# A change to a kernel

A Trainium2 kernel in Tile. Each change is traced through the code before it is run; then its result is given, and at the end why.

## The inputs

From the reference program:

~~~python
D_MODEL = 1024
BATCH = 1
SEQ = 256
DEPTH = 2
MLA_HEADS = 8
MLA_Q_RANK = 512
MLA_KV_RANK = 256
MLA_NOPE = 128
MLA_ROPE = 64
MLA_V = 128
ROPE_THETA = 10000.0
Q_BLOCK = 128
NSA_HEADS = 16
NSA_GROUPS = 4
NSA_DK = 96
NSA_DV = 64
CMP_LEN = 32
CMP_STRIDE = 16
SEL_BLOCK = 64
SEL_TOPN = 16
WINDOW = 512
NSA_Q_BLOCK = 64
N_BRANCH = 3
FORCE = 1e6
REL_BUCKETS = 32
REL_MAX_DIST = 128
D_FF = 2816
N_EXPERTS = 8
TOP_K = 2
D_FF_EXPERT = 3584
MOE_BLOCK = 256
LN_EPS = 1e-5
RMS_EPS = 1e-6
kernel_name = 'hybrid_mla_nsa_deepnorm_moe'
~~~

The reference program's inputs, by name, type and shape:

~~~text
x: float32 [1, 256, 1024]
mla_w_in: float32 [1, 1024, 832]
mla_q_norm: float32 [1, 512]
mla_w_q_up: float32 [1, 512, 1536]
mla_kv_norm: float32 [1, 256]
mla_w_kv_up: float32 [1, 256, 2048]
mla_w_out: float32 [1, 1024, 1024]
nsa_w_in: float32 [1, 1024, 3504]
nsa_cmp_pe_k: float32 [1, 32, 96]
nsa_cmp_w1_k: float32 [1, 32, 96, 96]
nsa_cmp_w2_k: float32 [1, 96, 96]
nsa_cmp_pe_v: float32 [1, 32, 64]
nsa_cmp_w1_v: float32 [1, 32, 64, 64]
nsa_cmp_w2_v: float32 [1, 64, 64]
nsa_w_out: float32 [1, 1024, 1024]
rel_bias: float32 [32, 16]
ffn_w_gate: float32 [1, 1024, 2816]
ffn_w_up: float32 [1, 1024, 2816]
ffn_w_down: float32 [1, 2816, 1024]
moe_w_router: float32 [1, 1024, 8]
moe_w_gate: float32 [1, 8, 1024, 3584]
moe_w_up: float32 [1, 8, 1024, 3584]
moe_w_down: float32 [1, 8, 3584, 1024]
ln_mix_g: float32 [2, 1024]
ln_mix_b: float32 [2, 1024]
ln_ffn_g: float32 [2, 1024]
ln_ffn_b: float32 [2, 1024]
~~~

## The kernel

This version passes the check below. Parts that the changes do not touch are left out, as marked.

~~~python
import math
from collections import deque
from contextlib import ExitStack
import concourse.bass as bass
import concourse.tile as tile
from concourse import mybir
F32 = mybir.dt.float32
F32R = mybir.dt.float32r
I32 = mybir.dt.int32
AF = mybir.ActivationFunctionType
ALU = mybir.AluOpType
AX = mybir.AxisListType
D = 1024
NEG = -1e30
ALPHA = math.sqrt(2.0)
LN_EPS = 1e-5
RMS_EPS = 1e-6
# ... lines 18 to 24 stand in the diff
    ctx = ExitStack()
    ctx.enter_context(tc.manual_schedule(engines={mybir.EngineType.PE}))
    man = ctx.enter_context(ExitStack())
    man.enter_context(tc.manual_schedule(engines={mybir.EngineType.DVE, mybir.EngineType.Activation, mybir.EngineType.Pool}))
    cp = ctx.enter_context(tc.tile_pool(name="const", bufs=1))
    st = ctx.enter_context(tc.tile_pool(name="stream", bufs=1))
    xp = ctx.enter_context(tc.tile_pool(name="xs", bufs=1))
    xo = ctx.enter_context(tc.tile_pool(name="xo", bufs=1))
    ps = ctx.enter_context(tc.tile_pool(name="ps", bufs=1, space=bass.MemoryType.PSUM))
    dp = ctx.enter_context(tc.tile_pool(name="dram", bufs=1, space=bass.MemoryType.DRAM))
    uid = [0]
    def nm(p):
        uid[0] += 1
        return f"{p}{uid[0]}"
    def f(ap):
        return ap.bitcast(F32)
    def pA():
        return ps.tile([128, 512], F32, tag="A", bufs=4, name=nm("pa"))
    def pB():
        return ps.tile([128, 512], F32, tag="B", bufs=2, name=nm("pb"))
    def pT():
        return ps.tile([128, 512], F32, tag="T", bufs=2, name=nm("pt"))
    HL, NR = 5, 5
    def slot(pool_, tag, bufs=1):
        return lambda: pool_.tile([128, 2048], F32, tag=tag, bufs=bufs, name=nm("raw"))
    s_raw = slot(st, "raw", NR)
    cyc = deque([s_raw])
    def load(src, shape, where=None):
        n = 1
        for s in shape:
            n *= s
        assert n <= 2048
# ... lines 57 to 80 left out
    def flush(n=99):
        for _ in range(min(n, len(los))):
            los.popleft()()
    free = deque(range(HL))
    def ring_half(z, n, dt=F32R):
        return st.tile([128, 1024], dt, tag=f"{z}{n}", bufs=1, name=nm(z))
    def split_half(raw, i, own=None, later=False, done=None, n_=None):
# ... lines 88 to 91 left out
        else:
            if n_ is None:
                free.rotate(-1)
                n_ = free[-1]
            hi, lo = ring_half("whi", n_), ring_half("wlo", n_)
        src = r[i]
        act.copy(hi[:, :h], src)
        def rest():
            (pool if later == "pool" else dve).tensor_tensor(lo[:, :h], src, f(hi[:, :h]), op=ALU.subtract)
            if done:
                done()
        los.append(rest)
        if later is not True:
            flush()
# ... lines 106 to 109 left out
        def w(k, c0=0, c1=None):
            return tuple(t[:, k % (na // 2), c0:nb if c1 is None else c1] for t in parts[k // (na // 2)])
# ... lines 112 to 114 left out
    class Chunk:
        def __init__(self, key, src, shape, uses, own, auto):
            self.key, self.src, self.shape, self.own, self.auto = key, src, shape, own, auto
            self.where, self.prev = None, []
            self.uses = [uses, uses]
            self.raw, self.parts, self.blocked = None, [None, None], own is not None
            self.whole = [False, False]
            self.plain, self.n = False, len(plan)
    cur = [0]
    plan, chunks, halves, ring, nload, last_in = [], {}, deque(), deque(), [0], {}
    places = {"raw": s_raw, "four": lambda: four()}
    for z in ("xna", "xnb", "lng", "xTh", "xTl"):
        places[z] = slot(xp, z)
    for z in ("s1", "s2", "x3Th", "x3Tl"):
        places[z] = lambda z=z: slot(ep, z)()
    places["xe"] = slot(xo, "xe", 2)
    for z in ("whi", "wlo"):
        places[z] = lambda z=z: ring_half(z, given[0], F32)
    def add(key, src, shape, uses, own=None, auto=True, where="raw", plain=False):
        c = Chunk(key, src, shape, uses, own, auto)
        c.plain = plain
        for z in dict.fromkeys(where) if isinstance(where, list) else [where]:
            q = last_in.setdefault(z, [])
            m = {"raw": NR, "four": 99, "xe": 2}.get(z, 1)
            if len(q) >= m:
                c.prev.append(q[-m])
            q.append(c)
        c.where = [places[z] for z in where] if isinstance(where, list) else places[where]
        plan.append(c)
        chunks[key] = c
        if not plain:
            halves.extend([(c, 0), (c, 1)])
    def fetch(c):
        assert all(z.whole[1] for z in c.prev), c.key
        c.raw = load(c.src() if callable(c.src) else c.src, c.shape, c.where)
    def loads():
        while nload[0] < len(plan):
            c = plan[nload[0]]
            if c.auto:
                if not all(z.whole[1] for z in c.prev):
# ... lines 155 to 157 left out
    def pump(n=1, later=False):
        for _ in range(n):
            if not halves:
                return
            c, i = halves[0]
            if c.raw is None or c.blocked or c.n > cur[0] + 5 and c.key[0][0] == "m" and len(c.key) > 3:
                return
            if c.own is None:
                if not free:
                    if ring[0][0].uses[ring[0][1]] > 0:
                        return
                    free.append(ring.popleft()[2])
                    if len(free) + len(ring) > ring_n[0]:
                        given.append(free.pop())
                        continue
                n_ = free.popleft()
                ring.append((c, i, n_))
            elif i == 0:
                c.own = c.own()
            halves.popleft()
            def done(c=c, i=i):
                c.whole[i] = True
                loads()
            c.parts[i] = split_half(c.raw, i, c.own, later, done, None if c.own else n_)
    def raw_of(*key):
        c = chunks[key]
        cur[0] = c.n
        assert c.plain and c.raw is not None, key
# ... lines 186 to 190 left out
    def used(*key):
        chunks[key].uses, chunks[key].whole = [0, 0], [True, True]
        loads()
    def get(*key):
# ... lines 195 to 197 left out
        def w(k, c0=0, c1=None):
            i = k // (na // 2)
            while c.parts[i] is None:
                m = len(halves)
                pump()
                assert len(halves) < m, (key, k, halves[0][0].key, ring[0][0].key if ring else None)
            if not c.whole[i]:
                flush()
            c.uses[i] -= 1
            assert c.uses[i] >= 0, key
            return tuple(t[:, k % (na // 2), c0:nb if c1 is None else c1] for t in c.parts[i])
        return w
    ring_n, given = [HL], []
    auto = [True]
    def mm3(o, l, r, first, last):
        lh, ll = l
        rh, rl = r
        pe.matmul(o, lh, rh, start=first, stop=False)
        pe.matmul(o, lh, rl, start=False, stop=False)
        pe.matmul(o, ll, rh, start=False, stop=last)
        if auto[0]:
            pump()
# ... lines 220 to 225 left out
    def fill(n):
        for _ in range(min(n, len(fq))):
            fq.popleft()()
# ... lines 229 to 246 left out
    def own_e():
        return [xo.tile([128, 2048], F32R, tag="xe", bufs=2, name=nm("woe")) for _ in range(2)]
    def own_m():
        return [ep.tile([128, 2048], F32R, tag=z, bufs=1, name=nm("wom")) for z in ("y", "s2")]
    for i in range(4):
        add(("win", i), wi[:, 2 * i:2 * i + 2, :], (2, 832), 7, where="raw" if i else ["xnb", "xe"])
# ... lines 253 to 262 left out
        add(("d", i), *rows(a["ffn_w_down"][0], i), 4, own)
    add_gu(0, own_f)
    add_gu(1, own_f)
    for i in range(2, NP):
        add_gu(i)
        add_d(i - 2, own_f if i == NP - 1 else None)
    add_d(NP - 2, own_f)
    add_d(NP - 1)
    add(("vs",), wn[:, :, 2560:2816], (8, 256), 8)
    for i in range(2):
        add(("vg", i), wn[:, 4 * i:4 * i + 4, 3200:3504], (4, 304), 4, None if i else own_e)
    ctile = {}
    cols = [("kc", 1536, 3), ("vc", 1920, 2), ("nq0", 0, 3), ("ks", 2176, 3), ("kw", 2816, 3)]
    cols += [(f"nq{g}", 384 * g, 3) for g in range(1, 4)]
    cols = [(k, c, c0 + 128 * c) for k, c0, n in cols for c in range(n)]
    for i in range(0, len(cols), 2):
        for j, (k, c, c0) in enumerate(cols[i:i + 2]):
            ctile[k, c] = i // 2, j
        add(("ct", i // 2), [wn[:, :, c0:c0 + 128] for _, _, c0 in cols[i:i + 2]], (16, 128), 8)
    if len(cols) % 2:
        c = plan[-1]
        c.uses[1], c.whole[1] = 0, True
        halves.pop()
    for kp in range(4):
        add(("no", kp), *rows(a["nsa_w_out"][0], kp), 4, own_x if kp == 1 else None,
            where=["xnb", "lng", "raw", "raw"][kp])
    order = [0]
    def widths(e):
        if e == 0:
# ... lines 292 to 298 stand in the diff
    def moe_src(key):
        k, e, j, i = key[:4]
        c0, wd = widths(e)[j]
        w = a[{"mg": "moe_w_gate", "mu": "moe_w_up", "md": "moe_w_down"}[k]][0]
        w = w[0] if e == 0 else w[bass.ds(order[e], 1)][0]
        if k == "md":
            if key[4:]:
                return w[c0:c0 + 512, i * 512:(i + 1) * 512].rearrange("(k p) n -> p k n", p=128)
            r0 = c0 + i * 256
            return w[r0:r0 + 256, :].rearrange("(k p) n -> p k n", p=128)
        m = 2 if wd == 1024 else 4
        return w.rearrange("(k p) n -> p k n", p=128)[:, m * i:m * i + m, c0:c0 + wd]
    def moe_keys():
        prev = None
        for e in range(E):
            for j, (c0, wd) in enumerate(widths(e)):
                for k in ("mg", "mu"):
                    yield from ((k, e, j, i) for i in range(wd // 256))
                if prev:
                    m = widths(prev[0])[prev[1]][1] // 256
                    yield from (("md", *prev, i) for i in ((0, 2, 1, 3) if m == 4 and prev[0] in PLAIN else range(m)))
                prev = e, j
        yield from (("md", *prev, i, 1) for i in range(2))
    first = [["four"] * 2] * 4 + ["raw"] * 5 + ["s1", "xe", "xTh", "xTl", "xna", "xe", "s2", "x3Tl", ["whi", "wlo"]]
    then = ["raw"] * 5 + ["s1", "xTh", "xTl", "xna", "s2", "x3Tl", ["whi", "wlo"]]
    keys = list(moe_keys())
    seq = first + then * 4 + (then + ["x3Th"]) * 30
    for n, key in enumerate(keys):
        where = seq[n]
        if n == len(keys) - 1 and not isinstance(where, list):
            where = seq[n + 1] if isinstance(seq[n + 1], list) else seq[n:n + 2]
        add(key, lambda key=key: moe_src(key), moe_shape(key), 4 if n < 4 else 2, own_m if n == 0 else None, auto=n >= len(first), where=where,
            plain=is_plain(key))
# ... lines 332 to 362 left out
    def evac2(hi, lo, src, hv=None):
        act.copy(hi, src)
        dve.tensor_tensor(lo, src, f(hi), op=ALU.subtract)
    def transpose_x(xn, xT, t, kk, bank=None):
        p = (bank or pT)()
        for i in range(4):
            k = 4 * kk + i
            pe.transpose(p[:, i * 128:(i + 1) * 128], xn[:, t, k * 128:(k + 1) * 128], ident)
        evac2(*(z[:, 4 * kk:4 * kk + 4, t * 128:(t + 1) * 128] for z in xT), p.rearrange("p (k n) -> p k n", k=4))
    def rpow(o, i):
        pool.tensor_tensor(o, i, nhalf.to_broadcast(list(i.shape)) if i.shape[-1] > 1 else nhalf, op=ALU.pow)
    H = [slice(0, 512), slice(512, 1024)]
# ... lines 375 to 378 left out
    def ln_square(sm, r, hf, scr):
        if hf == 0:
            dve.tensor_scalar(sm[:, 2:3], sm[:, 0:1], -2.0 / D, None, op0=ALU.mult)
        act.activation(scr, r[:, H[hf]], AF.Square, bias=sm[:, 2:3], accum_out=sm[:, 3 + hf:4 + hf])
# ... lines 383 to 385 left out
    def ln_rstd(sm):
        dve.tensor_scalar(sm[:, 7:8], sm[:, 3:4], sm[:, 4:5], 1.0 / D, op0=ALU.add, op1=ALU.mult)
        dve.tensor_scalar(sm[:, 7:8], sm[:, 7:8], sm[:, 6:7], LN_EPS, op0=ALU.subtract, op1=ALU.add)
        rpow(sm[:, 8:9], sm[:, 7:8])
    def ln_gain(sm, r, z, g, hf):
        dve.scalar_tensor_tensor(z[:, H[hf]], r[:, H[hf]], sm[:, 5:6], g[:, H[hf]], op0=ALU.add, op1=ALU.mult)
    def ln_out(sm, z, b, hf):
        dve.scalar_tensor_tensor(z[:, H[hf]], z[:, H[hf]], sm[:, 8:9], b[:, H[hf]], op0=ALU.mult, op1=ALU.add)
    def ln_tile(xr, hsrc, xn, t, g, b):
        r = xn[:, t, :]
        sm = ln_sums()
        def s1():
            scr = ln_scr()
            for i, c in enumerate(H):
# ... lines 400 to 414 left out
    for kk in range(2):
        for t in range(2):
            transpose_x(x0, xT, t, kk, pT if kk else pA)
        pump(1)
# ... lines 419 to 430 left out
    pump(2)
# ... lines 432 to 435 left out
    for j in (6, 0, 1, 2, 3, 4, 5):
        for k in (6, 7):
            latent(j, k)
        if j == 6:
            act.copy(krl, krp[:64, :256])
# ... lines 441 to 444 left out
        dve.scalar_tensor_tensor(lT[1][:, j, :], p, gq[:, j:j + 1], f(lT[0][:, j, :]), op0=ALU.mult, op1=ALU.subtract)
# ... lines 446 to 448 left out
    pump(3)
# ... lines 450 to 455 left out
    def q_rope(t):
# ... lines 457 to 459 left out
        pqr.append(p)
# ... lines 461 to 486 left out
    def rope_kT():
# ... lines 488 to 490 left out
        act.copy(krT, p[:, :256])
# ... lines 492 to 503 left out
    def rope_qT(t):
# ... lines 505 to 507 left out
        act.copy(qrT[:, :, t * 128:(t + 1) * 128], p.rearrange("p (c n) -> p c n", c=4))
# ... lines 509 to 538 left out
    act.copy(kr, p[:, :128].rearrange("p (t n) -> p t n", t=2))
# ... lines 540 to 549 left out
    pump(2)
# ... lines 551 to 554 left out
    act.copy(rbc, p.rearrange("p (q n) -> p q n", q=2))
    pq.append(go(1))
# ... lines 557 to 564 left out
    pump(2)
# ... lines 566 to 569 left out
    pump(2)
    g_ln, b_ln = bc_load(a["ln_mix_g"][0], a["ln_mix_b"][0])
    oT = tuple(xo.tile([128, 8, 256], F32R, tag="xe", bufs=2, name=nm("oT")) for _ in range(2))
# ... lines 573 to 598 left out
    def att_t(h):
        sm_, _ = aS.pop(h)
# ... lines 601 to 604 left out
        act.copy(pt_, p[:, :384])
        aS[h, 1] = pt_
    def att_v(h):
        pt_ = aS.pop((h, 1))
# ... lines 609 to 612 left out
    def accum(acc, t, w, lhs, kp, nk, kks=(0, 1)):
        if acc[t] is None:
            acc[t] = [pA(), pA()]
        for kk in kks:
            k = 2 * kp + kk
            for hf in range(2):
                mm3(acc[t][hf], lhs(k, t * 128, t * 128 + 128), w(kk, hf * 512, hf * 512 + 512), k == 0, k == nk - 1)
    acc = [None, None]
    def cut(pair):
        return lambda k, c0, c1: (pair[0][:, k, c0:c1], pair[1][:, k, c0:c1])
    def wo(t, kp, kks=(0, 1)):
        accum(acc, t, get("mo", kp), cut(oT), kp, 8, kks)
# ... lines 625 to 631 left out
    for h in range(8):
# ... lines 633 to 637 left out
        pump(2)
# ... lines 639 to 653 left out
    pump(2)
    wo(0, 3)
    L = [ln_tile(x0, acc[t], x1, t, g_ln, b_ln) for t in range(2)]
    now(L[0])
    wo(1, 2)
    pump(2, 'pool')
# ... lines 660 to 673 left out
    pump(1)
    now(L[1][2:])
    pump(1)
# ... lines 677 to 688 left out
    def nat_h(i, t):
        p = pn.pop((i, t))
# ... lines 691 to 694 left out
    def nat_T(i):
        hT = h_tiles()
        for t in range(2):
# ... lines 698 to 700 left out
            evac2(*(z[:, :, t * 128:(t + 1) * 128] for z in hT), p[:, :256].rearrange("p (c n) -> p c n", c=2))
        return hT
# ... lines 703 to 727 left out
    def ffn_gu(i):
        hT = h_tiles()
# ... lines 730 to 735 left out
        for c in range(2):
# ... lines 737 to 741 left out
            evac2(hT[0][:, c, :], hT[1][:, c, :], hh)
        return hT
    acc = [None, None]
    hTs = {}
    def dn(t, i):
        accum(acc, t, get("d", i), lambda k, c0, c1: tuple(z[:, k % 2, c0:c1] for z in hTs[i]), i, FF // 128)
    hTs[0] = nat_T(0)
    for i in range(2, NP):
# ... lines 750 to 755 left out
        if i == 4:
            p = pT()
            pe.matmul(p[:16, :384], rb, ohb, start=True, stop=True)
            act.copy(bv, p[:16, :384])
# ... lines 760 to 767 left out
    pump(5)
    L = [ln_tile(x1, acc[t], x2, t, g_ln, b_ln) for t in range(2)]
# ... lines 770 to 773 left out
    def dn_last(kk):
        accum(acc, 1, get("d", NP - 1), lambda k, c0, c1: tuple(z[:, k % 2, c0:c1] for z in hTs[NP - 1]), NP - 1,
              FF // 128, (kk,))
    dn_last(0)
    pump(1)
# ... lines 779 to 789 left out
    tp = ctx.enter_context(tc.tile_pool(name="four", bufs=1))
    def four(dt=F32):
        return tp.tile([128, 1024], dt, tag="four", bufs=4, name=nm("four"))
# ... lines 793 to 806 left out
    def t_tile(key, c, p, ks=range(8)):
# ... lines 808 to 810 left out
    def heads_T(key, put, scale=None, eng=None):
        S = {}
        def go(c, q):
# ... lines 814 to 818 left out
            while q == 3 and b < 128:
                h, ro = divmod(c * 128 + b, 96)
                n_ = min(96 - ro, 128 - b, {0: 128, 32: 32, 64: 64, 96: 32}[b], {0: 128, 32: 32, 64: 64}[ro])
                if eng is act or eng is None and c != 1:
                    act.activation(put(h)[ro:ro + n_, :], p[b:b + n_, :256], AF.Copy, scale=scale or 1.0)
                else:
                    dve.tensor_copy(put(h)[ro:ro + n_, :], p[b:b + n_, :256])
                b += n_
# ... lines 827 to 868 left out
    act.copy(wrs[:, :, 0:8], wr)
    dve.tensor_tensor(wrs[:, :, 8:16], wr, f(wrs[:, :, 0:8]), op=ALU.subtract)
# ... lines 871 to 878 left out
    act.copy(pek, p[:96, :32])
    act.copy(pev, p[:64, 32:64])
    w1k = [four()[:96, :768].rearrange("p (l e) -> p l e", l=8) for _ in range(4)]
# ... lines 882 to 895 left out
    def cmp_x(srcT, pe_t, dd, nc_):
        nl_ = 32 // nc_
        X = ce.tile([128, nl_, 4, 15], F32, name=nm("X"))
        for c in range(nc_):
            for g in range(4):
                base = srcT[:, g, :]
                win = bass.AP(tensor=base.tensor, offset=base.offset + c, ap=[base.ap[0], [nc_, nl_], [16, 15]])
# ... lines 903 to 905 left out
    def cmp_hidden(X, w1, dd, nc_, dst):
# ... lines 907 to 914 left out
        act.copy(h, p[:dd, :60])
# ... lines 916 to 940 left out
    act.copy(kcmpT[:, :, :15], p[:96, :60].rearrange("p (g n) -> p g n", g=4))
    T = [four().rearrange("p (h n) -> p h n", h=4) for _ in range(4)]
# ... lines 943 to 960 left out
    def cmp_s(g):
# ... lines 962 to 973 left out
        dve.tensor_tensor(s8, s8, m0[:, :, None].to_broadcast([128, 8, 16]), op=ALU.subtract)
        act.activation(s8, s8, AF.Exp)
        cS[g] = s, m
    def cmp_d(g):
        s, m = cS.pop(g)
# ... lines 979 to 988 left out
    def cmp_t(g):
# ... lines 990 to 993 left out
        act.copy(aC[g], p[:, :256])
# ... lines 995 to 1008 left out
    for i in range(4):
        act.copy(vcmp[32 * i:32 * i + 32, :, i, :], p[32 * i:32 * i + 32, :256].rearrange("p (g n) -> p g n", g=4))
# ... lines 1011 to 1019 left out
        m = lp.tile([128, 4], F32, tag="nm", bufs=4, name=nm("nm"))
# ... lines 1021 to 1033 left out
    def nsa_t(t, sm, eng):
# ... lines 1035 to 1040 left out
        (dve.tensor_copy if eng is dve else act.copy)(sT[:, :nb * 128], p[:, :nb * 128])
        return sT
    O, late = {}, []
    def nsa_v(g, i, t, sTs):
# ... lines 1045 to 1055 left out
        if i == 3:
            late.append((g, t))
    def nsa_o(g, t):
        k0 = 2 * (g % 2)
        evac2(*(z[:, k0:k0 + 2, t * 128:(t + 1) * 128] for z in oT[g // 2]),
              O.pop((g, t))[:, :256].rearrange("p (c n) -> p c n", c=2))
    def xe_tile(dt=F32R):
        return xo.tile([128, 2048], dt, tag="xe", bufs=2, name=nm("xe"))
    oT = []
    for _ in range(2):
        x = xe_tile()
        oT.append(tuple(z.rearrange("p (c n) -> p c n", c=4) for z in (x[:, :1024], x[:, 1024:])))
    acc = [None, None]
    def wo(t, kp, kks=(0, 1)):
        accum(acc, t, get("no", kp), lambda k, c0, c1: tuple(z[:, k % 4, c0:c1] for z in oT[k // 4]), kp, 8, kks)
# ... lines 1071 to 1075 left out
    for n in range(NS + LT):
        if n < NS:
            g, i, t = steps[n]
            if n % 8 == 0:
# ... lines 1080 to 1084 left out
                else:
                    chunks["no", 1].blocked = False
                    fq.extend([lambda t=t, kp=kp, kk=kk: wo(t, kp, (kk,)) for t, kp in ((0, 0), (0, 1), (0, 2))
                               for kk in range(2)])
# ... lines 1089 to 1091 left out
        if n in (0, 1, 5, 8, 11, 15, 16, 18, 19, 20, 21, 23, 24, 25, 26, 27, 28, 30, 31, 32, 33, 34, 35):
            pump(1, True)
# ... lines 1094 to 1105 left out
        if 0 <= n - LS < NS:
            aT[n - LS] = nsa_t(steps[n - LS][2], aS.pop(n - LS), dve if n in (1, 2, 4, 9, 10, 12, 17, 18, 20, 25, 26, 28, 33, 34, 36) else act)
        while late:
            nsa_o(*late.pop(0))
        if 0 <= n - LT < NS and (n - LT) % 2:
            nsa_v(*steps[n - LT], [aT.pop(n - LT - 1), aT.pop(n - LT)])
        flush()
    fill(99)
    while late:
        nsa_o(*late.pop(0))
    wo(1, 0, (0,))
    pump(2)
# ... lines 1118 to 1121 left out
    ep = el.enter_context(tc.tile_pool(name="moe", bufs=1))
# ... lines 1123 to 1125 left out
    def wmoe(*key):
        if key in chunks and any(chunks[key].uses):
            return get(*key)
        return wload(moe_src(key), moe_shape(key))
    pre(0, 1, 4, 5, 6, 7, 8, 9)
    chunks["mg", 0, 0, 0].blocked = False
    pump(1)
    pump(1, "pool")
    pump(1, True)
# ... lines 1135 to 1137 left out
    x3T = (ep.tile([128, 8, 256], F32R, tag="x3Th", name="x3Th"), ep.tile([128, 8, 256], F32R, tag="x3Tl", name="x3Tl"))
    lg = ep.tile([128, 2, 8], F32, name="lg")
    lgT = ep.tile([128, 2, 128], F32, tag="hTp", bufs=2, name="lgT").rearrange("p a b -> p (a b)")[:16]
    two = ep.tile([16, 8], F32, name="two")
    dve.tensor_tensor(two, ident[:16, 0:8], ident[:16, 8:16], op=ALU.add)
    sel = ep.tile([128, 2, 8], F32, name="sel")
    choice = ep.tile([128, 6, 8], F32, name="choice")
    posm, coef = choice[:, 0:2], choice[:, 2:4]
    cs = ep.tile([128, 2, 2], F32, name="cs")
    cmp = ep.tile([128, 2, 128], F32, tag="hTp", bufs=2, name="cmp")
    cmp = [cmp[:, i].rearrange("p (t e f) -> p t e f", t=2, e=8) for i in range(2)]
    L = [ln_tile(x2, acc[t], x3, t, g_ln, b_ln) for t in range(2)]
    now(L[0])
    flush()
# ... lines 1152 to 1154 left out
    pump(1, "pool")
# ... lines 1156 to 1160 left out
    pump(1, "pool")
# ... lines 1162 to 1170 left out
    def logits():
# ... lines 1172 to 1178 left out
        act.copy(lgT, q)
    def logits_T():
        p = pT()
        for t in range(2):
            pe.matmul(p[:, t * 8:t * 8 + 8], lgT[:, t * 128:t * 128 + 128], two, start=True, stop=True)
        dve.tensor_copy(lg, p[:, :16].rearrange("p (t e) -> p t e", t=2))
    def choose():
# ... lines 1186 to 1195 left out
        dve.tensor_tensor(coef, lg, cs[:, 0, :, None].to_broadcast([128, 2, 8]), op=ALU.subtract)
# ... lines 1197 to 1206 left out
    ordered = ep.tile([128, 6, 8], F32, name="ordered")
    most = ordered[0:1, 0, 0:1]
    ordi = ep.tile([1, 24], I32, name="ordi")
    fold = ep.tile([128, 8], F32, name="fold")
    upper = ep.tile([128, 128], F32, name="upper")
    dve.tensor_scalar(upper, iota[:, :128], 64.0, -64.0, op0=ALU.is_ge, op1=ALU.mult)
    shift = ep.tile([128, 64], F32R, name="shift")
    act.copy(shift, ident[:, 64:128])
    cnti = ep.tile([1, 2], I32, name="cnti")
# ... lines 1216 to 1230 left out
    def arrange():
        w = four()
        key, rank = w[:, 0:8], w[:, 8:16]
        gt, at = (w[:, i:i + 64].rearrange("p (a b) -> p a b", a=8) for i in (64, 128))
        z = w[:, 256:640].rearrange("p (q a b) -> p q a b", q=6, a=8)
        dve.scalar_tensor_tensor(key, cnt, 8.0, tie, op0=ALU.mult, op1=ALU.add)
# ... lines 1237 to 1239 left out
        dve.tensor_tensor(at, rank[:, None, :].to_broadcast([128, 8, 8]),
                          turn[:, :, None].to_broadcast([128, 8, 8]), op=ALU.is_equal)
        dve.tensor_tensor(z, choice[:, :, None, :].to_broadcast([128, 6, 8, 8]),
                          at[:, None].to_broadcast([128, 6, 8, 8]), op=ALU.mult)
        dve.tensor_reduce(ordered, z, axis=AX.X, op=ALU.add)
        dve.tensor_scalar(fold, ordered[:, 4], 64.5, None, op0=ALU.is_lt)
        dve.tensor_tensor(key[0:1], fold[0:1], power[0:1], op=ALU.mult)
        dve.tensor_reduce(rank[0:1, 0:1], key[0:1], axis=AX.X, op=ALU.add)
        dve.tensor_copy(ordi[:, :16].rearrange("p (a b) -> p a b", a=2), ordered[0:1, 4:6])
        dve.tensor_copy(ordi[:, 16:17], rank[0:1, 0:1])
        by[0] = ordered
        val = nc.values_load_multi_w_load_instructions
        order.extend(val(ordi[0:1, 9:16], engines=[mybir.EngineType.SP], min_val=0, max_val=7)[1])
    def small_ones():
        return nc.values_load_multi_w_load_instructions(ordi[0:1, 16:17], engines=[mybir.EngineType.PE], min_val=0,
                                                        max_val=255)[1][0]
    def dense(p, t, w, kh):
        for k in range(4):
            kk = 4 * kh + k
            mm3(p, sl(x3T, slice(None), kk, slice(t * 128, t * 128 + 128)), w(k), kk == 0, kk == 7)
    def gather(e, base):
        G = {"n": None, "plain": e in PLAIN and base == 0}
        def onehot():
            oh = ep.tile([128, 2, 128], F32R, tag="oh", bufs=2, name=nm("oh"))
            ohT = ep.tile([128, 2, 128], F32R, tag="ohT", bufs=2, name=nm("ohT"))
            slot_of = iota[:, base:base + 128]
            if base == 0:
                slot_of = ep.tile([128, 128], F32, tag="slot", bufs=1, name=nm("slot"))
                dve.scalar_tensor_tensor(slot_of, upper, fold[:, e:e + 1], iota[:, :128], op0=ALU.mult, op1=ALU.add)
# ... lines 1269 to 1275 stand in the diff
        def tokens(kk, i0):
            if i0 == 0:
                S["p"] = pT()
            p = S["p"]
            for i in range(i0, i0 + 2):
                k = 4 * kk + i
                for t in range(2):
                    pe.matmul(p[:, i * 128:(i + 1) * 128], x3[:, t, k * 128:(k + 1) * 128], f(G["oh"][:, t, :]),
                              start=t == 0, stop=t == 1)
            if i0 and G["plain"]:
                act.copy(G["xe"][:, 4 * kk:4 * kk + 4, 0:128], p.rearrange("p (k n) -> p k n", k=4))
            elif i0:
                evac2(*(G["xe"][:, 4 * kk:4 * kk + 4, q:q + 128] for q in (0, 128)), p.rearrange("p (k n) -> p k n", k=4))
        def onehot_T():
            p = pT()
            for t in range(2):
                pe.transpose(p[:, t * 128:(t + 1) * 128], f(G["oh"][:, t, :]), ident)
            act.copy(G["ohT"], p[:, :256].rearrange("p (t n) -> p t n", t=2))
        return G, [onehot] + [lambda kk=kk, i0=i0: tokens(kk, i0) for kk in range(2) for i0 in (0, 2)] + [onehot_T]
    def hid(pg, pu):
        sh = four()
        sg, hh = sh[:, :512], sh[:, 512:]
# ... lines 1298 to 1314 stand in the diff
            return
        with tc.If(is_big(n)) as b:
# ... lines 1317 to 1323 stand in the diff
                for c in range(4):
                    pe.transpose(p[:, c * 128:(c + 1) * 128], hh[:, c * 128:(c + 1) * 128], ident)
        def twice():
            for p, hh in zip(ps_, hs):
                for c in range(4):
# ... lines 1329 to 1335 stand in the diff
        def full():
            for p, hh in zip(ps_, hs):
                for c in range(4):
                    pe.transpose(p[:, c * 128:(c + 1) * 128], hh[:, c * 128:(c + 1) * 128], ident)
        def both():
            for c in range(m):
                pe.transpose(ps_[0][:, c * 128:(c + 1) * 128], hs[0][:, c * 128:(c + 1) * 128], ident)
            blank(ps_[1] if len(hs) > 1 else ps_[0][:, 256:])
        big_or_small(n, full, both)
        hT = four()
        for i, (p, eng) in enumerate(zip(ps_, (act.copy, dve.tensor_copy))):
            eng(hT[:, i * 512:(i + 1) * 512], p)
        return [hT[:, c * 128:(c + 1) * 128] for c in range(4 * len(hs))]
    def blank(o):
        n = o.shape[-1]
        mm(o, low[:, 0:128], low[:, 0:n], True, True)
    def hid_G(G):
        p = pT()
        for c in range(4):
            for t in range(2):
# ... lines 1356 to 1362 stand in the diff
    def dense_u(t, kh):
        dense(pu[t], t, get("mu", 0, 0, kh), kh)
    hds = []
    def hidden(t):
        hh = hid(pg[t], pu[t])
        hd = four(F32R)
        hds.append((hd[:, :512], hd[:, 512:]))
        evac2(*hds[t], hh)
    if not tap:
        L[1][0]()
    dense_g(0, 0)
    if not tap:
        now(L[1][1:])
    pump(1)
    dense_g(0, 1)
    transpose_x(x3, x3T, 1, 0)
    transpose_x(x3, x3T, 1, 1)
    pump(1)
    pre(13, 14)
    g_ln, b_ln = bc_load(a["ln_ffn_g"][1], a["ln_ffn_b"][1])
    dense_u(0, 0)
    logits()
    dense_g(1, 0)
    y = ep.tile([128, 2, D], F32, tag="y", name="y")
    pre(15)
    pump(1)
    logits_T()
    choose()
    dense_g(1, 1)
    pump(1)
    slots()
    weigh()
    G0, th = gather(0, 0)
    th[0]()
    dense_u(0, 1)
    scale(0)
    hidden(0)
    scale(1)
    dense_u(1, 0)
    pump(1)
    dense_u(1, 1)
    hidden(1)
    pre(16)
# ... lines 1406 to 1415 stand in the diff
    count0 = nc.values_load_multi_w_load_instructions(cnti[0:1, 0:1], engines=[mybir.EngineType.PE], min_val=0,
                                                      max_val=256)[1][0]
    def is_big(n):
        return n[0] > 64 if n[1] is None else (n[0] & n[1]) < 1
    def is_small(n):
        return n[0] < 65 if n[1] is None else (n[0] & n[1]) > 0
    low = xp.tile([128, 512], F32R, tag="lnsc", bufs=1, name="low")
    pool.memset(f(low[0:64]), 0.0)
    def kept(key, d):
        if key in chunks:
            chunks[key].uses = [u + d for u in chunks[key].uses]
    def passes(n, todo, post=None):
        def three():
            for o, x, (rh, rl), first, last in todo:
                mm(o, x[:, 0:128], rh, first, False)
                mm(o, x[:, 0:128], rl, False, False)
                mm(o, x[:, 128:256], rh, False, last)
        def two():
            for o, x, (rh, rl), first, last in todo:
                mm(o, x[:, 64:192], rh, first, False)
                mm(o[:64], x[:, 0:64], rl, False, last)
            whole(post)
        big_or_small(n, three, two)
    def mm(o, l, r, first, last):
        pe.matmul(o, l, r, start=first, stop=last, skip_group_check=True)
    def whole(p):
        if p is not None:
            mm(p[:64], shift, low, False, True)
    fixes, fixing = deque(), [None]
    def fix():
        if fixes and fixing[0] is None:
            fixing[0] = fixes.popleft()
            act.copy(low[64:128], fixing[0][64:128])
    def fixed():
        p, fixing[0] = fixing[0], None
        return p
    def rest(n=4):
        if auto[0]:
            pump(n)
    def raws(*key):
        if key in chunks and any(chunks[key].uses):
            return raw_of(*key)
        return by_row(load(moe_src(key), moe_shape(key)))
    def done_with(*ks):
        for key in ks:
            if key in chunks and any(chunks[key].uses):
                used(*key)
    def ffn(which, e, j, G, hold=False):
# ... lines 1464 to 1466 left out
        for i in range(wd // 256):
            key = which, e, j, i
            w = wmoe(*key)
            kept(key, 1)
            passes(n, [(o, G["xe"][:, m * i + kk, :], w(kk, h * 512, h * 512 + 512), m * i + kk == 0, m * i + kk == 7)
                       for kk in range(m) for h, o in enumerate(b)], fixed())
            kept(key, -1)
# ... lines 1474 to 1482 left out
    def ffn_plain(which, e, j, G):
        wd, x = widths(e)[j][1], G["xe"]
        b = [pA() for _ in range(wd // 512)]
        hw, nc_ = wd // 2, wd // 256
        for i in range(0, nc_, 2):
            ks = [(which, e, j, i + q) for q in range(2)]
            w = [z for key in ks for z in raws(*key)]
            k0 = 0 if nc_ == 2 else 2 * i
            def one():
                for k, z in enumerate(w, k0):
                    for h, o in enumerate(b):
                        mm(o, x[:, k, 0:128], z[:, h * 512:h * 512 + 512], k == 0, k == 7)
            def two():
                for k, z in enumerate(w, k0):
                    for q in range(2):
                        mm(b[0][64 * q:64 * q + 64, 0:hw], x[:, k, 0:64], z[:, q * hw:(q + 1) * hw], k == 0, k == 7)
                if i == nc_ - 2:
                    blank(b[1] if len(b) > 1 else b[0][:, hw:])
            big_or_small(G["n"], one, two)
            done_with(*ks)
            rest()
            fill(4)
        return b
    def down(e, j, hT, acc, G, between=lambda i: None):
        wd, n = widths(e)[j][1], G["n"]
        last_j = j == len(widths(e)) - 1
        if G["plain"]:
            half = wd // 256
            for i in range(max(1, wd // 512)):
                ks = [("md", e, j, i), ("md", e, j, i + 2)] if wd == 1024 else [("md", e, j, 0), ("md", e, j, 1)]
                w = [z for key in ks for z in raws(*key)]
                ts = [2 * i, 2 * i + 1] if wd == 1024 else [0, 1]
                if wd == 512 and i:
                    break
                last = last_j and (wd == 512 or i == 1)
                def one():
                    for q in range(2):
                        for r, t in enumerate(ts):
                            for hf in range(2):
                                mm(acc[hf], hT[t + half * q], w[2 * q + r][:, H[hf]], j == 0 and t + q == 0,
                                   last and q == 1 and r == 1)
                def two():
# ... lines 1525 to 1532 stand in the diff
                between(i)
            return
        m = wd // 256
        for i in range(m):
# ... lines 1537 to 1562 stand in the diff
    def down_tail(e, j, hT, acc, i, G):
        key = "md", e, j, i, 1
        w = raws(*key)
        for t in range(2):
            def one():
                for q in range(2):
                    mm(acc[i], hT[t + 2 * q], w[t + 2 * q], False, t == 1 and q == 1)
            def two():
                for q in range(2):
                    mm(acc[i][64 * q:64 * q + 64], hT[t][:, 64 * q:64 * q + 64], w[t + 2 * q], False, t == 1)
            big_or_small(G["n"], one, two)
            fill(2)
        done_with(key)
    def outs(acc, hf):
        oo = four(F32R)
        oo = oo[:, :512], oo[:, 512:]
        evac2(*oo, acc[hf])
        return oo
    def scatter(e, oo, ohT, hf, t, sums=None):
        c = slice(hf * 512, hf * 512 + 512)
        p = pT()
        pe.matmul(p, ohT[:, t, :], oo[hf][0], start=True, stop=False)
        pe.matmul(p, ohT[:, t, :], oo[hf][1], start=False, stop=True)
        dve.scalar_tensor_tensor(y[:, t, c], p, by[0][:, 2 + t, e:e + 1], y[:, t, c], op0=ALU.mult, op1=ALU.add,
# ... lines 1587 to 1593 stand in the diff
        for n, (e, base) in enumerate(todo):
            nxt = None
            for j in range(4):
                if prev is not None and prev[:2] == (e, j):
                    continue
                last = n == len(todo) - 1 and j == 3
                if G["plain"]:
                    g = ffn_plain("mg", e, j, G)
                else:
                    g = ffn("mg", e, j, G)
                if prev is not None:
                    phT = prev[3]()
                if j == 1 and len(order) == 1:
                    arrange()
                if j == 1 and n > 0:
                    fq.extend([lambda hf=hf, t=t, a=pend: scatter(*a, hf, t) for hf in range(2) for t in range(2)])
                if j == 2 and n + 1 < len(todo):
                    if not small:
                        small.append(small_ones())
                    nxt["n"] = small[0], 1 << todo[n + 1][0]
                    fq.extend(th[1:])
                u = ffn_plain("mu", e, j, G) if G["plain"] else ffn("mu", e, j, G, last)
                fill(99)
                auto[0] = bool(halves)
                hT = None
                if prev is not None:
                    pe_, pj, pG = prev[:3]
                    if pj == 0:
                        acc = [pB(), pB()]
                    if pe_ != e or G["plain"]:
                        while fixes or fixing[0] is not None:
                            fix()
                            with tc.If(is_small(G["n"])):
                                whole(fixed())
                        hT = hidden_of(g, u, G, e)
                        down(pe_, pj, phT, acc, pG)
                    else:
                        def between(i):
                            nonlocal hT
                            if hT is None and not fixes and fixing[0] is None:
                                hT = hidden_of(g, u, G, e)
                        down(pe_, pj, phT, acc, pG, between)
                    if pj == 3:
                        pend = (pe_, [outs(acc, hf) for hf in range(2)], pG["ohT"])
                else:
                    hT = hidden_of(g, u, G, e)
                prev = (e, j, G, hT)
# ... lines 1641 to 1643 left out
            if nxt is not None:
                G = nxt
        oo = []
        hT = hT()
        if end is not None:
            end(lambda hf: down_tail(e, 3, hT, acc, hf, G), lambda hf: oo.append(outs(acc, hf)),
                lambda hf, t, sums: scatter(e, oo, G["ohT"], hf, t, sums))
            return
        down(e, 3, hT, acc, G)
        for hf in range(2):
            oo.append(outs(acc, hf))
        for hf in range(2):
# ... lines 1656 to 1662 left out
    def n_out(t, hf, z):
        ln_out(sums[t], z[:, t, :], b_ln, hf)
        sp.dma_start(out[0, t * 128:(t + 1) * 128, H[hf]], z[:, t, H[hf]])
# ... lines 1666 to 1696 left out
    assert not halves and all(c.uses == [0, 0] for c in plan)
    man.close()
    free.clear()
    free.extend(z for z in range(HL) if z not in given)
    vmax = nc.values_load(cnti[0:1, 1:2], min_val=0, max_val=256)
    with tc.If(vmax > 128):
# ... lines 1703 to 1708 left out
        for t in range(2):
            for hf in range(2):
                dve.tensor_reduce(sums[t][:, hf:hf + 1], y[:, t, H[hf]], axis=AX.X, op=ALU.add)
# ... lines 1712 to 1719 left out
def constants():
# ... lines 1721 to 1741 left out
    assert packed.shape[1] == sum(n for _, n in CONST_COLS)
# ... lines 1743 to 1761 left out
    data = {n: _np.ascontiguousarray(inputs[n]) for n in _INS}
# ... lines 1763 to 1772 left out
~~~

## The check

Each version is built for the chip and then run in the instruction-level simulator with its race detector on. The run must end, and the outputs must be finite and agree with the reference within bounds. A version can fail by a data race, a semaphore race, a deadlock, NaN or inf, wrong values, a read of memory that it has not written, or a refusal by the build. The simulator fills memory that was never written with NaN and refuses most reads of bytes that still belong to an earlier tile. Tile gives a tile its slot at its first write; tiles of one tag take their slots in the order in which the code first writes them, while other ready work may be reordered; a deadlock over slots is found when the kernel is built.

## Change 1, to the kernel above

~~~diff
--- before.py
+++ after.py
@@ -18,7 +18,7 @@
 E = 8
 FE = 3584
 FF = 2816
-PLAIN = 2, 4, 6, 7
+PLAIN = 0, 2, 4, 6, 7
 def body(tc, a, out, tap=None, upto=9):
     nc = tc.nc
     pe, act, dve, pool, sp = nc.tensor, nc.scalar, nc.vector, nc.gpsimd, nc.sync
@@ -292,7 +292,7 @@
             return [(0, 512), (512, 1024), (1536, 1024), (2560, 1024)]
         return [(0, 1024), (1024, 1024), (2048, 1024), (3072, 512)]
     def is_plain(key):
-        return key[1] in PLAIN or key[0] == "md" and key[1] == 0 and key[3] % 2 == 1
+        return key[1] in PLAIN and (key[0] == "md" or key[1:3] != (0, 0))
     def moe_shape(key):
         c0, wd = widths(key[1])[key[2]]
         return (2, 1024) if key[0] == "md" and not key[4:] or key[0] != "md" and wd == 1024 else (4, 512)
@@ -1269,7 +1269,7 @@
             for t in range(2):
                 dve.tensor_scalar(oh[:, t, :], slot_of, by[0][:, t, e:e + 1], None, op0=ALU.is_equal)
             G["oh"], G["ohT"] = oh, ohT
-            x = ep.tile([128, 2048], F32R, tag="x3Th", bufs=1, name=nm("xe")) if (e, base) == (0, 0) else (
+            x = ep.tile([128, 2048], F32, tag="x3Th", bufs=1, name=nm("xe")) if (e, base) == (0, 0) else (
                 xe_tile(F32 if G["plain"] else F32R))
             G["xe"] = x.rearrange("p (k n) -> p k n", k=8)
         S = {}
@@ -1298,17 +1298,12 @@
         act.activation(sg, pg, AF.Silu)
         dve.tensor_tensor(hh, sg, pu, op=ALU.mult)
         return hh
-    def hT_evac(p, e):
+    def hT_evac(p):
         p = p.rearrange("p (c n) -> p c n", c=4)
-        m = 2 if e == 0 else 4
         hT = four(F32R).rearrange("p (c n) -> p c n", c=4)
-        act.copy(hT[:, :m, :128], p[:, :m])
-        as_is = None
-        if m == 2:
-            as_is = ep.tile([128, 2, 128], F32, tag="hTp", bufs=2, name=nm("hTp"))
-            act.copy(as_is, p[:, m:])
-        dve.tensor_tensor(hT[:, :m, 128:], p[:, :m], f(hT[:, :m, :128]), op=ALU.subtract)
-        return [hT[:, c] if c < m else as_is[:, c - m] for c in range(4)]
+        act.copy(hT[:, :, :128], p)
+        dve.tensor_tensor(hT[:, :, 128:], p, f(hT[:, :, :128]), op=ALU.subtract)
+        return [hT[:, c] for c in range(4)]
     def big_or_small(n, big, small):
         if n is None:
             big()
@@ -1317,7 +1312,7 @@
             big()
         with b.Else():
             small()
-    def hid_T(hs, n, e):
+    def hid_T(hs, n):
         ps_ = [pT() for _ in hs]
         def full():
             for p, hh in zip(ps_, hs):
@@ -1329,7 +1324,7 @@
                     for o in (c * 128, c * 128 + 64):
                         pe.transpose(p[:, o:o + 64], hh[0:64, c * 128:(c + 1) * 128], ident[0:64, 0:64])
         big_or_small(n, full, twice)
-        return [t for p in ps_ for t in hT_evac(p, e)]
+        return [t for p in ps_ for t in hT_evac(p)]
     def hid_T_plain(hs, n):
         ps_ = [pT() for _ in hs]
         m = len(hs) * 2
@@ -1356,7 +1351,9 @@
                 for q in range(2):
                     pe.matmul(p[:, c * 128:(c + 1) * 128], hds[t][q][:, c * 128:(c + 1) * 128], G["oh"][:, t, :],
                               start=t == 0 and q == 0, stop=t == 1 and q == 1)
-        return hT_evac(p, 0)
+        hT = four()[:, :512]
+        act.copy(hT, p)
+        return [hT[:, c * 128:(c + 1) * 128] for c in range(4)]
     pg, pu = [pA(), pA()], [pA(), pA()]
     def dense_g(t, kh):
         dense(pg[t], t, get("mg", 0, 0, kh), kh)
@@ -1406,10 +1403,14 @@
     now(th[1:5])
     pump(1)
     hT0 = hid_G(G0)
-    pump(1)
+    flush()
+    while ring:
+        c, i, n_ = ring.popleft()
+        assert c.uses[i] == 0
+        free.append(n_)
     ring_n[0] -= 1
+    given.append(free.pop())
     th[5]()
-    pump(1)
     pre(17)
     loads()
     auto[0] = True
@@ -1525,8 +1526,9 @@
                     for r, t in enumerate(ts):
                         for hf in range(2):
                             for q in range(2):
-                                mm(acc[hf][64 * q:64 * q + 64], hT[t][:, 64 * q:64 * q + 64], w[2 * q + r][:, H[hf]],
-                                   j == 0 and t == 0, last and r == 1)
+                                h = hT[t + half * q][:, 0:64] if (e, j) == (0, 0) else hT[t][:, 64 * q:64 * q + 64]
+                                mm(acc[hf][64 * q:64 * q + 64], h, w[2 * q + r][:, H[hf]], j == 0 and t == 0,
+                                   last and r == 1)
                 big_or_small(n, one, two)
                 done_with(*ks)
                 rest()
@@ -1537,26 +1539,11 @@
             key = "md", e, j, i
             ts = hT[2 * i], hT[2 * i + 1]
             first, last = j == 0 and i == 0, last_j and i == m - 1
-            if e == 0 and is_plain(key):
-                w = raws(*key)
-                def one():
-                    for kk in range(2):
-                        for hf in range(2):
-                            mm(acc[hf], ts[kk], w[kk][:, H[hf]], False, last and kk == 1)
-                def two():
-                    for hf in range(2):
-                        for q in range(2):
-                            mm(acc[hf][64 * q:64 * q + 64], ts[q][:, 0:64], w[q][:, H[hf]], False, last)
-                    whole(post)
-                post = fixed()
-                big_or_small(n, one, two)
-                done_with(key)
-            else:
-                w = wmoe(*key)
-                kept(key, 1)
-                passes(n, [(acc[hf], ts[kk], w(kk, hf * 512, hf * 512 + 512), first and kk == 0, last and kk == 1)
-                           for kk in range(2) for hf in range(2)], fixed())
-                kept(key, -1)
+            w = wmoe(*key)
+            kept(key, 1)
+            passes(n, [(acc[hf], ts[kk], w(kk, hf * 512, hf * 512 + 512), first and kk == 0, last and kk == 1)
+                       for kk in range(2) for hf in range(2)], fixed())
+            kept(key, -1)
             rest()
             fix()
             between(i)
@@ -1587,7 +1574,7 @@
                                  accum_out=sums[t][:, hf:hf + 1] if sums is not None else None)
     def hidden_of(b, u, G, e):
         hs = [hid(g, z) for g, z in zip(b, u)]
-        return lambda: hid_T_plain(hs, G["n"]) if G["plain"] else hid_T(hs, G["n"], e)
+        return lambda: hid_T_plain(hs, G["n"]) if G["plain"] else hid_T(hs, G["n"])
     def run(todo, G, prev, end=None):
         pend = None
         small = []
~~~

### Trace

1. The hunks in order.
- H1: `PLAIN` gains expert turn 0. This alters `G["plain"]`, the `md` order in `moe_keys` and `is_plain`.
- H2: `is_plain` is true for all turn-0 keys except `mg`/`mu` at (0, 0).
- H3: the (0, 0) gather tile, tag `x3Th`, becomes F32.
- H4 to H6: `hT_evac` and `hid_T` lose `e`, `as_is` and one use of tag `hTp`.
- H7: `hid_G` copies PSUM tag T into `four()[:, :512]`, four [128, 128] slices.
- H8: two `pump(1)` go. `flush()`, a drain of `ring` with an assert, and `given.append(free.pop())` come in.
- H9: the small branch of plain `down` takes `hT[t + half * q][:, 0:64]` at (0, 0).
- H10: the mixed turn-0 branch of non-plain `down` goes.
- H11: the call `hid_T(hs, G["n"])`.

2. H1 and H2, the key stream. `widths(0)` is 512, 1024, 1024, 1024. Keys 0 to 3 are mg/mu(0,0,0..1), still split, uses 4. Keys 4 to 7 are mg(0,1), 8 to 11 mu(0,1), 12 and 13 md(0,0,0..1), 14 to 17 mg(0,2). All of 4 to 17 are now plain. The key count is unchanged, so `seq[n]` gives the same places. For prev = (0,1), m = 4 and the order is 0, 2, 1, 3. Plain `down` takes [0, 2] at i = 0 and [1, 3] at i = 1, which agrees. `first` has 18 entries. Key 17 loads into `["whi", "wlo"]` through `ring_half(z, given[0], F32)`.

3. H8, is `given[0]` filled, and safely? Before, `pump` filled it at `len(free) + len(ring) > ring_n[0]`. Now the halves of keys 4 to 17 do not exist, so the next half belongs to turn 1, about 40 keys later. There `c.raw is None` and `pump` returns, so the old path would never fill `given`. The drain moves every ring entry to `free`. `free.pop()` gives one, and `pre(17)` follows it. After that `ring_n[0]` is 4 and free plus ring is 4, so `4 > 4` is false and no second slot is given away.

4. Does `assert c.uses[i] == 0` hold? The ring can hold halves of keys 1 to 3 (key 0 has `own_m`). Each `dense` call reads k = 0..3 of a (4, 512) chunk, two uses per half. Two calls per key (t = 0, 1) bring 4 to 0. All eight `dense_g`/`dense_u` calls are printed above the drain, and the `no` chunks were consumed before the drain. `flush()` empties `los`, so every pending `lo` write is issued before key 17 takes a new tile of that tag. The assert holds.

5. Raw slots now live until `used`, not until the split. Can a plain read find `c.raw` None? `fetch` asserts that the `prev` chunks are whole. The manual fetches `pre(0, 1, 4..9)`, `pre(13, 14)`, `pre(15)`, `pre(16)`, `pre(17)` have at most earlier-layer chunks as `prev`. For key 14 in `xe` (m = 2), q[-2] precedes key 10. Where 2, 3, 10, 11 and 12 are fetched is left out. Key 18 needs key 4, which `ffn_plain("mg", 0, 1)` frees first. `then` holds 12 places. The largest demand before a release is one pair, taken in key order. Turns 6 and 7 are consecutive plain turns on the same rotation, and each `done_with` calls `loads()`, so the next pair's predecessor, 12 keys back, is always done.

6. Tag `xe`, two slots. Keys 10 and 14 sit there. Key 10 is now held until `ffn_plain("mu", 0, 1)` at i = 2, and key 14 until `ffn_plain("mg", 0, 2)` at i = 0. The next `xe_tile` is turn 1's gather tile. Its first write is in `tokens`, queued by `fq.extend(th[1:])` at j == 2, after `g`. Both holders have been read in program order by then, so no slot cycle forms. Tag `x3Th` reappears in `seq` only from index 66. Turn 0 ends near index 37.

7. H3, operands. With `G["plain"]` true, `tokens` writes `act.copy(G["xe"][:, 4*kk:4*kk+4, 0:128], ...)` for kk = 0, 1, covering k 0..7, columns 0:128. `ffn_plain` reads `x[:, k, 0:128]` or `0:64`. Columns 128:256 are unwritten and read only by `passes`, which turn 0 at base 0 no longer reaches. F32 lhs meets F32 raw rows, the dtype `xe_tile(F32 ...)` gives the other plain turns.

8. H7. `hid_G` writes all four 128-column groups of `p`. The copy fills `hT` [128, 512], with hidden rows on partitions and slots on columns. ScalarE may read PSUM. Tag `four`, bufs 4, at this point holds sh(1), hd0 and hd1 at most. The number of `four` tiles is one, as before. At j = 1 the live tiles are hT0 and the two `hid` tiles, and `down` frees hT0 before `phT` of j = 1 is written. `arrange`'s tile adds at most one, so the total is at most 4.

9. H9, big branch at (0,0): wd 512, half 2, ts [0, 1], w has four rows. It uses `hT[t + 2q]` with `w[2q + r]`, giving pairs 0-0, 1-1, 2-2, 3-3. `first` is set only at t + q == 0 per bank. The pairing is right.

10. H9, small branch. q = 0 writes partitions 0:64 with hT[0], hT[1] against w[0], w[1]. q = 1 writes 64:128 with hT[2], hT[3] against w[2], w[3]. Do the two starts at t == 0 in one bank clash? The Trainium skill, "PSUM — Partial Sum Buffer", states that a first matmul clears bits only on the quadrants it writes. Quadrants 0-1 and 2-3 are disjoint, so neither clears the other.

11. Who adds the two halves? `is_small` reads `n[0] < 65` on `count0`, and `fold` is count < 64.5. `scatter` contracts `ohT` over all 128 slot partitions. With fold = 1, `slot_of` maps columns 64:128 to 0..63, so both halves reach the token. G0's `onehot` runs before `arrange`. What `fold[:, 0]` holds then is set in lines left out. The removed `two()` wrote the same partition halves at turn 0 and depended on the same sum, and `th[0]` is not moved.

12. j = 1 to 3, small. `ffn_plain.two` puts hidden halves on partition halves and blanks `b[1]`. `blank` contracts over all 128 partitions of `low`. Only `low[0:64]` is memset in the printed lines, and `low[64:128]` is written by `fix()`. Previously turn 0's non-plain `ffn` could feed `fixes` early. Now `blank` at turn 0 comes before any `fix`. It runs only if `count0` ≤ 64. Turn 0 uses weight `w[0]`, and 512 assignments over 8 experts average 64, so this branch is possible. Whether lines left out write `low[64:128]` earlier is not printed, and the count depends on data.

13. H4 to H6, H10, H11. `hT_evac` writes both halves of all four groups from `p`, and its only caller now serves non-plain turns. The removed block's `fixed()` remains in the `passes` call. At the boundary from turn 0 to turn 1, `pe_ != e` drains `fixes` under `G["n"]` before plain `down`, which takes no `post`.

14. Weighing. Apart from the fetches of keys 2, 3, 10, 11 and 12, the bookkeeping of steps 2 to 6 closes on printed lines, and the big path of turn 0 is complete and correctly paired. One fault remains possible: `blank` reading `low[64:128]` before its first write. It needs `count0` ≤ 64 and no earlier write in the lines left out, so the printed code does not make it certain. The riskiest new access on the certain path is key 17's load into the given ring slot, closed by `flush()` and `assert c.uses[i] == 0`. A pass is expected, with an unwritten read as the next likeliest outcome.

Verdict before the run: it passes the check (chance of passing: 62 in 100).

### Result

The version read memory that it had not written, or went out of bounds.

~~~text
RuntimeError: Attempt to read data for sbuf tensor low_5490 (id: 672) accessed memory that's potentially conflicting with
  - lnsc802_5215 (line 378, 
~~~

## Trying a fix

Step 12 names this fault. `low_5490` is the tile `low`, and `lnsc802_5215` is an earlier tile of tag `lnsc`. The message is cut after line 378. Turn 0's `blank` reads partitions 64:128, which no write covers, so the initial memset must cover all 128.

~~~diff
--- before.py
+++ after.py
@@ -1422,5 +1422,5 @@
         return n[0] < 65 if n[1] is None else (n[0] & n[1]) > 0
     low = xp.tile([128, 512], F32R, tag="lnsc", bufs=1, name="low")
-    pool.memset(f(low[0:64]), 0.0)
+    pool.memset(f(low[:, 0:512]), 0.0)
     def kept(key, d):
         if key in chunks:
~~~

The memset precedes every `blank` and fills the whole tile with zeros, so `low.T @ low` is finite. `fix()` later replaces 64:128 and must follow the memset, an order Tile supplies, and `shift` still sees zeros in 0:64. No tile or space is added. The remaining risk is a fault further on in turn 0's small branch, in the plain `down` pairing or the raw places of the key stream, which the stopped run has not shown. Chance of passing: 82 in 100.

The patched version passed the check.

The run confirms that zeroing all 128 partitions closes the refused read and that no later fault stops the check; it was not run on a chip. That `blank` was the reader remains an inference. In the cause, "which no write covers" is too broad: `act.copy(low[64:128], ...)` in `fix()` covers them, but later. The patch removes the unwritten read by initialising the bytes and gives up nothing of the change. By the printed code no result that is used depends on those bytes, so it quiets the check and leaves the kernel's results as they were.

## Why change 1 failed

The check's rule decides: a tile owns its bytes only once it has written them. Before the change the first `blank` came at turn 2, after the non-plain turns 0 and 1. Their `fix()` copy stands outside any `If`, so it wrote the upper half first. That `fixes` was filled there rests on omitted lines of `ffn`.

By the code only the checker objects: the small branches of `hid_T_plain` and `down` never use what derives from blanked columns, and after a `fix()` `blank` writes non-zero filler anyway.

The trace in hindsight. Step 12 found the fault: "Now `blank` at turn 0 comes before any `fix`." It then softened it with "Whether lines left out write `low[64:128]` earlier is not printed", and step 14 leaned on that. The printed code nearly closes that escape. `low` is created just before the memset, and the printed definitions after it show one other writer, `fix()`. The omitted lines of `ffn` are not reached before the first `ffn_plain`, because `G["plain"]` is true at turn 0.

Apart from that, the count remained open. Step 12's own mean, 256 × 2 / 8 = 64, already satisfies `n[0] < 65`, so the small branch was about an even chance. Step 14 named the fault as possible but, without support, gave the small branch the lesser weight and looked for its riskiest access elsewhere.

Step 6 is loose: `x3Th` first appears in `seq` at index 78 (18 + 48 + 12), not 66. Its conclusion stands. Step 5 gives turns 6 and 7 a predecessor 12 keys back; by then the rotation is `then + ["x3Th"]`, 13 places, so it is 13 keys back, which only adds slack. The trace named no second fault, and the patched version showed none.

To carry over. When a change moves an earlier turn onto another code path, list for each partly initialised tile that path reads which call wrote the remaining partitions before, and whether that call still comes first. A data-dependent branch that the inputs can take should be traced as if it is taken; here the threshold even sat at the mean count.
